# A change to a kernel

A Trainium2 kernel in Tile for eight cores. Each change is traced through the code before it is run; then its result is given, and at the end why.

## The inputs

From the reference program:

~~~python
D_MODEL = 1024
BATCH = 1
SEQ = 512
DEPTH = 1
DEC_BATCH = 1
DEC_SEQ = 1024
PAST_LEN = 128
D_MIX = D_MODEL
D_HYENA = D_MIX // 2
D_RET = D_MIX - D_HYENA
HYENA_ORDER = 2
N_RET_HEADS = 4
RET_HEAD_DIM = D_RET // N_RET_HEADS
RET_CHUNK = 128
D_FF = 2816
FILT_EMB = 33
FILT_BANDS = (FILT_EMB - 1) // 2
FILT_HIDDEN = 64
ROPE_BASE = 10000.0
NORM_EPS = 1e-6
HYENA_TARGET = 1e-2
FAST_DECAY_PCT = 0.3
SLOW_DECAY_PCT = 1.5
D_IN = (HYENA_ORDER + 1) * D_HYENA + 4 * D_RET
kernel_name = 'hybrid_hyena_retention_encoder'
~~~

The reference program's inputs, by name, type and shape, before any split over the cores:

~~~text
x_prompt: bfloat16 [1, 512, 1024]
x_sample: bfloat16 [1, 1024, 1024]
ffn1_pre_g: bfloat16 [1, 1024]
ffn1_w1: bfloat16 [1, 1024, 2816]
ffn1_w3: bfloat16 [1, 1024, 2816]
ffn1_w2: bfloat16 [1, 2816, 1024]
ffn1_post_g: bfloat16 [1, 1024]
mix_pre_g: bfloat16 [1, 1024]
w_in: bfloat16 [1, 1024, 3584]
short_w: bfloat16 [1, 3, 1536]
short_b: bfloat16 [1, 1536]
filt_w1: bfloat16 [1, 33, 64]
filt_b1: bfloat16 [1, 64]
filt_w2: bfloat16 [1, 64, 64]
filt_b2: bfloat16 [1, 64]
filt_w3: bfloat16 [1, 64, 64]
filt_b3: bfloat16 [1, 64]
filt_w4: bfloat16 [1, 64, 2048]
filt_freq: bfloat16 [1, 64]
hyena_bias: bfloat16 [1, 2, 512]
ret_log_decay_f: bfloat16 [1, 4]
ret_log_decay_b: bfloat16 [1, 4]
w_out: bfloat16 [1, 1024, 1024]
mix_post_g: bfloat16 [1, 1024]
ffn2_pre_g: bfloat16 [1, 1024]
ffn2_w1: bfloat16 [1, 1024, 2816]
ffn2_w3: bfloat16 [1, 1024, 2816]
ffn2_w2: bfloat16 [1, 2816, 1024]
ffn2_post_g: bfloat16 [1, 1024]
~~~

## The kernel

This version passes the check below. Parts that the changes do not touch are left out, as marked.

~~~python
import math
from contextlib import ExitStack
import ml_dtypes
import numpy as np
import concourse.bass as bass
import concourse.tile as tile
from concourse import mybir
from concourse.libnrt import ArmIdentity
from concourse.kernels.custom_comms.operand import get_peer_info
from concourse.kernels.custom_comms.mesh import (
    tile_mesh_allgather_device,
    tile_mesh_alltoall_device,
)
BF = mybir.dt.bfloat16
I32 = mybir.dt.int32
F32 = mybir.dt.float32
AF = mybir.ActivationFunctionType
OP = mybir.AluOpType
GROUPS = [list(range(8))]
EPS = 1e-6
D = 1024
FF = 2816
NFT = FF // 128
NT = 192
ALL8 = ("core_a", "core_b", "hbm")
MAGIC = 12582912.0
LNEXP = "natural_log_exp_and_others"
ACT = mybir.EngineType.Activation
def input_shard_spec():
    return {
        "x_prompt": (None, ALL8, None),
        "x_sample": (None, ALL8, None),
        "hyena_bias": (None, None, ALL8),
        "ret_log_decay_f": (None, ("core_a", "core_b")),
        "ret_log_decay_b": (None, ("core_a", "core_b")),
    }
def _bf(a):
    return np.ascontiguousarray(np.asarray(a, dtype=np.float32).astype(ml_dtypes.bfloat16))
def _f32(a):
    return np.ascontiguousarray(np.asarray(a, dtype=np.float32))
def _dft(L):
    H = L // 2
# ... lines 43 to 50 left out
    T = H // 128
    def pack(ms):
        a = np.stack(ms)
        return a.reshape(4, T, 128, H).transpose(2, 0, 1, 3).reshape(128, 4 * T * H)
    return pack([m[o] for o in order]), pack([m[o].T for o in order])
def _tables():
# ... lines 57 to 71 left out
        be = (np.cos(phi) - np.sin(phi)).reshape(-1, 128)
# ... lines 73 to 78 left out
    for j in range(6):
        L = 1024 if j < 4 else 512
# ... lines 81 to 113 left out
def kernel(tc, ins, outs):
    nc = tc.nc
    pid = nc.partition_id()
    PE, V, S, G, SP = nc.tensor, nc.vector, nc.scalar, nc.gpsimd, nc.sync
# ... lines 118 to 120 left out
    with order, stack, nc.allow_non_contiguous_dma(reason="small vectors"):
        P = stack.enter_context(tc.sbuf_pool(name="persist", bufs=1))
        W = stack.enter_context(tc.sbuf_pool(name="wts", bufs=8))
        N = stack.enter_context(tc.sbuf_pool(name="norm", bufs=2))
        psA = stack.enter_context(tc.psum_pool(name="psA", bufs=4))
        psM = stack.enter_context(tc.psum_pool(name="psM", bufs=3))
        psS = stack.enter_context(tc.psum_pool(name="psS", bufs=1))
        def mmt(shape, dt=F32):
            return psM.tile(shape, dt, name="mm", tag="m")
        def flt(shape, dt=F32):
            return psS.tile(shape, dt, name="fl", tag="s")
        def acct(shape):
            return psA.tile(shape, F32, name="acc", tag="a")
        def sst(shape=(128, NT)):
            return psS.tile(list(shape), F32, name="ss", tag="s")
        def wt(shape):
            return W.tile(shape, BF, name="w", tag="w")
        xs = P.tile([128, D], BF, name="xs", tag="xs")
        xp = P.tile([64, D], BF, name="xp", tag="xp")
        mats = P.tile([128, 768], BF, name="mats")
        ident, anti, swp, ones, mean10, mean7 = (mats[:, i * 128 : (i + 1) * 128] for i in range(6))
        A = stack.enter_context(tc.sbuf_pool(name="act", bufs=4))
        class Ffn:
            def __init__(self, nm, wt):
                self.wt = wt
                self.w1 = ins[nm + "_w1"][0].rearrange("(k p) f -> p k f", p=128)
                self.w3 = ins[nm + "_w3"][0].rearrange("(k p) f -> p k f", p=128)
                self.w2 = ins[nm + "_w2"][0].rearrange("(f p) d -> p f d", p=128)
                self.xg = self.rs = None
                self.Y = [acct([128, 2, NT]) for _ in range(4)]
                self.pend = []
                self.w = {}
            def down(self):
                f, a, w2c, j = self.pend.pop(0)
                for dk in range(8):
                    PE.matmul(
                        self.Y[dk // 2][:, dk % 2, :],
                        w2c[:, j, dk * 128 : (dk + 1) * 128],
                        a[:],
                        start=(f == 0 and dk % 2 == 0),
                        stop=(f == NFT - 1),
                        skip_group_check=True,
                    )
            def load(self, c, part):
                if part == 0:
                    self.w[c] = [self.wt([128, 8, 256]), self.wt([128, 8, 256]), self.wt([128, 2, D])]
                if part < 2:
                    src = (self.w1, self.w3)[part][:, :, c * 256 : (c + 1) * 256]
                else:
                    src = self.w2[:, 2 * c : 2 * c + 2, :]
                SP.dma_start(out=self.w[c][part][:], in_=src)
            def chunk(self, c):
                if c not in self.w:
                    for part in range(3):
                        self.load(c, part)
                for j in range(2):
                    self.tile(c, j)
            def tile(self, c, j):
                w1c, w3c, w2c = self.w[c]
                ps = mmt([128, 2, NT])
                for i, w in enumerate((w1c, w3c)):
                    for k in range(8):
                        PE.matmul(ps[:, i, :], w[:, k, j * 128 : (j + 1) * 128], self.xg[:, k, :], start=(k == 0), stop=(k == 7))
                t1 = A.tile([128, NT], F32, name="t1", tag="t1")
                V.tensor_tensor(t1[:], ps[:, 0, :], self.rs[:], OP.mult)
                s = A.tile([128, NT], BF, name="s", tag="s")
                S.activation(s[:], t1[:], AF.Silu)
                a = A.tile([128, NT], BF, name="a", tag="a")
                V.tensor_tensor(a[:], ps[:, 1, :], s[:], OP.mult)
                self.pend.append((2 * c + j, a, w2c, j))
                if len(self.pend) > 2:
                    self.down()
            def finish(self):
                preload(self.pend[-1][1])
                for dk in range(8):
                    for f, a, w2c, j in self.pend:
                        PE.matmul(
                            self.Y[dk // 2][:, dk % 2, :],
                            w2c[:, j, dk * 128 : (dk + 1) * 128],
                            a[:],
                            start=False,
                            stop=(f == NFT - 1),
                            skip_group_check=True,
                        )
        gst0 = P.tile([8, 128], BF, name="gst0")
        gst = P.tile([40, 128], BF, name="gst")
        gst2 = P.tile([16, 128], BF, name="gst2")
        brow = P.tile([1, 192], BF, name="brow")
        ctab = P.tile([128, 486], F32, name="ctab")
        rot = ctab[:, 0:384].rearrange("p (a b) -> p a b", a=2)
        coef, misc, sel = ctab[:, 384:420], ctab[:, 420:422], ctab[:, 422:486]
        lgt = P.tile([128, 2], BF, name="lgt")
        hbr = P.tile([1, 2, 64], BF, name="hbr")
        wst = ExitStack()
        W1 = wst.enter_context(tc.sbuf_pool(name="wts1", bufs=13))
        Q = wst.enter_context(tc.sbuf_pool(name="filt", bufs=1))
        win = Q.tile([128, 12, 64], F32, name="win")
        zf = Q.tile([66, 2, 768], BF, name="zf", tag="gp")
        fw1 = Q.tile([66, 128], BF, name="fw1")
        fw2 = Q.tile([128, 128], BF, name="fw2")
        fw3 = Q.tile([128, 128], BF, name="fw3")
        fw4 = Q.tile([128, 2, 256], BF, name="fw4")
        def wt1(shape):
            return W1.tile(shape, BF, name="w1", tag="w1")
# ... lines 225 to 232 left out
        epsb = P.tile([128, 1], F32, name="epsb")
        one1 = P.tile([128, 1], F32, name="one1")
        dum = P.tile([128, 1], F32, name="dum")
# ... lines 236 to 241 left out
        wz = P.tile([128, 512], BF, name="wz", tag="sq")
# ... lines 243 to 248 left out
        def later(out, in_):
            tiny.append((out, in_))
# ... lines 251 to 274 left out
        G.dma_start(out=ctab[:], in_=tab["ctab"][bass.ds(pid, 1), :, :].rearrange("o p a -> (o p) a"))
        G.dma_start(out=win[:], in_=tab["win"][bass.ds(pid, 1), :, :].rearrange("o p (a b) -> (o p) a b", a=12))
# ... lines 277 to 283 left out
        xT = P.tile([128, 8, NT], F32, name="xT")
        idf = P.tile([128, 128], F32, name="idf")
        onef = P.tile([128, 128], F32, name="onef")
        G.memset(onef[:], 1.0)
        G.tensor_copy(idf[:], ident)
        gT = P.tile([128, 72], F32, name="gT")
# ... lines 290 to 292 left out
        def rstd_row(out, x, floor):
            l = N.tile([128, NT], F32, name="ln", tag="ln")
            S.activation(l[:], x, AF.Ln, bias=floor)
            S.activation(out, l[:], AF.Exp, scale=-0.5)
        def preload(like):
            with tc.manual_schedule(engines={ACT}):
                S.copy(dum[0 : like.shape[0], :], like[:, 0:1])
                S.preload_act_table_set(LNEXP)
        def tok_sums(ss, sq, k):
            PE.matmul(ss[:], mean10, sq[:, k, :], start=(k == 0), stop=(k == 7))
        def rms(ss, tagn):
            rs = P.tile([128, NT], F32, name="rs" + tagn)
            es = P.tile([128, NT], F32, name="es" + tagn)
            rstd_row(rs[:], ss, epsb[:])
            V.tensor_scalar(es[:], ss, EPS, EPS, OP.add, OP.mult)
            return rs, es
        def first_norm():
            xg = P.tile([128, 8, NT], BF, name="xg1", tag="xg")
            sq = P.tile([128, 8, NT], BF, name="sq1", tag="sq")
            ss = sst()
            for k in range(8):
                ps = psA.tile([128, NT], BF, name="tp", tag="a") if k % 2 else mmt([128, NT], BF)
# ... lines 315 to 325 left out
        def prenorm(x, gcol, tagn):
            xg = P.tile([128, 8, NT], BF, name="xg" + tagn, tag="xg")
            sq = P.tile([128, 8, NT], BF, name="sq" + tagn, tag="sq")
# ... lines 329 to 338 left out
        def postnorm(Y, x, g, es, tagn):
            sq = P.tile([128, 8, NT], BF, name="sqp" + tagn, tag="sq")
# ... lines 341 to 347 left out
            sc = N.tile([128, NT], F32, name="sc", tag="sc")
            if es is not None:
                x2 = N.tile([128, NT], F32, name="x2", tag="x2")
# ... lines 351 to 354 left out
            for k in range(8):
                t = N.tile([128, NT], F32, name="t", tag="t")
# ... lines 357 to 360 left out
        lg = P.tile([128, 2], F32, name="lg")
        g05 = P.tile([128, 16], F32, name="g05")
        frq = P.tile([128, 1], F32, name="frq")
        bfr = P.tile([128, 3], F32, name="bfr")
        dsc = P.tile([128, 9, 64], BF, name="dsc")
        TS = P.tile([128, 1920], BF, name="TS", tag="xs")
        TP = P.tile([64, 960], BF, name="TP", tag="xp")
        KT = P.tile([128, 2, 2, 12, 64], BF, name="KT")
        FW = P.tile([128, 10240], BF, name="FW")
        def fview(t, T):
            base, H = (0, 512) if T == 4 else (8192, 256)
            return t[:, base : base + 4 * T * H].rearrange("p (m t h) -> p m t h", m=4, t=T)
        sdg = [wt([128, 6, 256]) for _ in range(2)]
        def side():
# ... lines 375 to 385 left out
            for s in range(9):
                G.tensor_scalar(dsc[:, s, :], sel[:], gT[:, 56 + s : 57 + s], None, OP.mult)
            src = [zf[:, 0, :], zf[:, 1, :]]
            h3 = None
            for li, w in enumerate((fw1, fw2, fw3)):
                yield
                y = Q.tile([128, 768], F32, name="fy", tag="fy")
                for c in range(2):
                    ps = flt([128, 384])
                    for i in range(2):
                        PE.matmul(ps[:], w[:], src[i][:, c * 384 : (c + 1) * 384], start=(i == 0), stop=(i == 1))
                    S.activation(y[:, c * 384 : (c + 1) * 384], ps[:], AF.Identity, bias=bfr[:, li : li + 1], scale=frq[:])
                kk = Q.tile([128, 768], F32, name="fk", tag="fk")
# ... lines 399 to 401 left out
                hi = Q.tile([128, 768], BF, name="fhi", tag="fhi%d" % (li % 2))
                if li < 2:
                    S.activation(kk[:], y[:], AF.Sin, scale=two_pi)
                    lo = Q.tile([128, 768], BF, name="flo", tag="flo")
                    S.activation(hi[:], y[:], AF.Sin, scale=two_pi)
                    V.tensor_tensor(lo[:], kk[:], hi[:], OP.subtract)
                    src = [hi[:], lo[:]]
                else:
                    S.activation(hi[:], y[:], AF.Sin, scale=two_pi)
                    h3 = hi
            yield
            hw = Q.tile([128, 12, 4, 64], BF, name="hw", tag="hw")
            ab = Q.tile([128, 12, 256], BF, name="ab", tag="ab")
            for j in range(6):
                if j == 3:
                    yield
                ps = flt([128, 2, 4, 64])
                PE.matmul(ps[:].rearrange("p a b c -> p (a b c)"), h3[:, j * 128 : (j + 1) * 128], fw4[:].rearrange("p a b -> p (a b)"), start=True, stop=True)
# ... lines 420 to 424 left out
            for (j0, j1, sc) in ((0, 8, 1.0 / 4096), (8, 12, 1.0 / 2048)):
                yield
                ss = sst((128, 2))
                for u in range(2):
# ... lines 429 to 437 left out
                rn = Q.tile([128, 2], F32, name="rn", tag="rn")
                V.reciprocal(rn[:], ss[:])
                V.tensor_scalar(rn[:], rn[:], sc, None, OP.mult)
                dgr = Q.tile([128, 256], F32, name="dgr", tag="dgr")
# ... lines 442 to 445 left out
                rnw = Q.tile([128, 256], F32, name="rnw", tag="rnw")
# ... lines 447 to 452 left out
                V.memset(row[:, :, 1, :], 0.0)
            yield
            gp = Q.tile([128, 12, 2, 2, 64], BF, name="gp", tag="gp")
            hv = hw[:].rearrange("p j (o d) c -> p j o d c", d=2)
# ... lines 457 to 463 left out
        for c in range(11):
            if c + 4 < 11:
                for part in range(3):
                    ffn1.load(c + 4, part)
            if c == 6:
                for i in range(5):
                    SP.dma_start(out=FW[:, i * 2048 : (i + 1) * 2048], in_=tab["dft_f"][:, i * 2048 : (i + 1) * 2048])
            for j in range(2):
                ffn1.tile(c, j)
                if c >= 1:
                    next(steps, None)
        for _ in steps:
            pass
        ffn1.finish()
        postnorm(ffn1.Y, xT, g05[:, 0:8], es1[:], "1")
        xg2, rs2, es2 = prenorm(xT, 16, "2")
        for (T, j0, kt0) in ((4, 0, 0), (2, 4, 8)):
            fv = fview(FW, T)
            for eo in range(2):
                for kt in range(T):
                    ps = mmt([128, 2, 2, 128])
                    for pm in range(2):
                        for nt in range(T):
                            PE.matmul(
                                ps[:, pm].rearrange("p a b -> p (a b)"),
                                fv[:, 2 * pm + eo, nt, kt * 128 : (kt + 1) * 128],
                                sdg[(eo + pm) % 2][:, j0 + nt, :],
                                start=(nt == 0),
                                stop=(nt == T - 1),
                            )
                    ki = kt0 + eo * T + kt
                    m = A.tile([128, 2, 192], F32, name="mk", tag="mk", bufs=2)
                    S.mul(m[:, 0, 0:128], ps[:, 1, 0], coef[:, 3 * ki + 1 : 3 * ki + 2])
                    S.mul(m[:, 1, 0:128], ps[:, 1, 1], coef[:, 3 * ki + 2 : 3 * ki + 3])
                    for ri in range(2):
                        V.scalar_tensor_tensor(
                            KT[:, ri, :, ki, :],
                            ps[:, 0, ri].rearrange("p (o c) -> p o c", o=2),
                            coef[:, 3 * ki + ri : 3 * ki + ri + 1],
                            m[:, ri, 0:128].rearrange("p (o c) -> p o c", o=2),
                            OP.mult,
                            OP.add,
                        )
        wst.close()
        mst = ExitStack()
        M = mst.enter_context(tc.sbuf_pool(name="mix", bufs=1, reuse_waits="tile"))
        IW = M.tile([128, 10240], BF, name="IW")
        win_ = ins["w_in"][0].rearrange("(k p) c -> p k c", p=128)
        sendH = M.tile([128, 8, 576], BF, name="sendH", tag="c1")
        recvH = M.tile([128, 8, 576], BF, name="recvH", tag="c2")
        rs2b = rs2[:].unsqueeze(1).broadcast_to([128, 2, NT])
        xst = ExitStack()
        WX = xst.enter_context(tc.sbuf_pool(name="wtsx", bufs=7, reuse_waits="tile"))
        def win_cols(c0):
            if 1536 <= c0 < 1536 + 7 * 256:
                w = WX.tile([128, 8, 256], BF, name="wx", tag="wx")
            else:
                w = wt([128, 8, 256])
            SP.dma_start(out=w[:], in_=win_[:, :, c0 : c0 + 256])
            return w
        def proj(w, j):
            ps = acct([128, NT])
            for k in range(8):
                PE.matmul(ps[:], w[:, k, j * 128 : (j + 1) * 128], xg2[:, k, :], start=(k == 0), stop=(k == 7))
            return ps
        hw_ = [win_cols(c * 256) for c in range(6)]
        for i in range(5):
            SP.dma_start(out=IW[:, i * 2048 : (i + 1) * 2048], in_=tab["dft_i"][:, i * 2048 : (i + 1) * 2048])
        rw = [win_cols(1536 + c * 256) for c in range(8)]
        for m in range(12):
            ps = proj(hw_[m // 2], m % 2)
            pr = m % 4
            V.tensor_tensor(
                sendH[:, 2 * pr : 2 * pr + 2, (m // 4) * NT : (m // 4 + 1) * NT],
                ps[:].unsqueeze(1).broadcast_to([128, 2, NT]),
                rs2b,
                OP.mult,
            )
        tile_mesh_alltoall_device(tc, recvH[:], sendH[:], replica_groups=GROUPS)
        nlb = A.tile([128, 1], F32, name="nlb", tag="nlb", bufs=1)
        V.tensor_scalar(nlb[:], lg[:, 1:2], -1.0, None, OP.mult)
        for (tl, np_, w, off, sh, col) in ((TS, 128, 960, 896, 64, 0), (TP, 64, 960, 448, 32, 1)):
            m = misc[0:np_, col : col + 1]
            bb = A.tile([128, 2], F32, name="bb", tag="bb%d" % col, bufs=1)
            V.tensor_scalar(bb[:, 0:1], lg[:, 0:1], misc[:, col : col + 1], None, OP.mult)
            V.tensor_scalar(bb[:, 1:2], nlb[:], misc[:, col : col + 1], None, OP.mult)
            a0, a1 = off - sh, off + np_
            for c0 in range(0, tl.shape[1], 960):
                io = W.tile([128, 1024], F32, name="io", tag="w")
                io = io[0:np_, 0:960]
                G.iota(io, [[1, 960]], base=c0 - off, channel_multiplier=-1, allow_small_or_imprecise_dtypes=True)
                e0, e1 = min(max(a0 - c0, 0), 960), min(max(a1 - c0, 0), 960)
                o = tl[:, c0 : c0 + 960]
                if e0 > 0:
                    S.activation(o[:, 0:e0], io[:, 0:e0], AF.Exp, scale=nlb[0:np_, :], bias=bb[0:np_, 1:2])
                if e1 < 960:
                    S.activation(o[:, e1:960], io[:, e1:960], AF.Exp, scale=lg[0:np_, 0:1], bias=bb[0:np_, 0:1])
                if e1 > e0:
                    d = A.tile([128, 2, 192], F32, name="dd", tag="mk", bufs=2)
                    d1, d2 = d[0:np_, 0, 0 : e1 - e0], d[0:np_, 1, 0 : e1 - e0]
                    V.tensor_scalar(d1, io[:, e0:e1], m, 0.0, OP.add, OP.max)
                    V.tensor_scalar(d2, io[:, e0:e1], m, 0.0, OP.add, OP.min)
                    V.tensor_scalar(d2, d2, nlb[0:np_, :], None, OP.mult)
                    V.scalar_tensor_tensor(d1, d1, lg[0:np_, 0:1], d2, OP.mult, OP.add)
                    S.activation(o[:, e0:e1], d1, AF.Exp)
        sendR = M.tile([128, 8, 640], BF, name="sendR", tag="c3")
        recvR = M.tile([128, 8, 640], BF, name="recvR")
        G.memset(sendR[64:128, :, 512:640], 0.0)
        rt = M.tile([128, 4, NT], F32, name="rt", tag="rt")
        V.tensor_tensor(rt[:, 0], rot[:, 0], rs2[:], OP.mult)
        V.tensor_tensor(rt[:, 1], rot[:, 1], rs2[:], OP.mult)
        for i in range(2):
            V.scalar_tensor_tensor(rt[:, 2 + i], rt[:, i], 128.0**-0.5, rs2[:], OP.mult, OP.mult)
        def rot_in(qk, h):
            ps = proj(rw[2 * qk + h // 2], h % 2)
            ab2 = A.tile([128, 2, NT], BF, name="rab", tag="rab", bufs=3)
            V.tensor_tensor(ab2[:], ps[:].unsqueeze(1).broadcast_to([128, 2, NT]), rt[:, 2 * qk : 2 * qk + 2], OP.mult)
            return ab2
        def rot_out(qk, h, ab2):
            ps2 = mmt([128, NT])
            PE.matmul(ps2[:], ident, ab2[:, 0], start=True, stop=False)
            PE.matmul(ps2[:], swp, ab2[:, 1], start=False, stop=True)
            if qk == 0:
                S.copy(sendR[:, 2 * h : 2 * h + 2, 0:64], ps2[:, 0:128].rearrange("p (a b) -> p a b", a=2))
                S.copy(sendR[:, 2 * h : 2 * h + 2, 64:96], ps2[:, 128:192].rearrange("p (a b) -> p a b", a=2))
            else:
                S.copy(sendR[:, 2 * h : 2 * h + 2, 192:384], ps2[:].unsqueeze(1).broadcast_to([128, 2, NT]))
        prev = None
        for qk in range(2):
            for h in range(4):
                cur = (qk, h, rot_in(qk, h))
                if prev:
                    rot_out(*prev)
                prev = cur
        rot_out(*prev)
        wv = rw[4:6]
        for (o, n, c0, np_) in ((0, 128, 384, 128), (128, 64, 512, 64)):
            ps = mmt([128, 512])
            for hh in range(2):
                for k in range(8):
                    PE.matmul(
                        ps[0:np_, hh * 256 : hh * 256 + 256], xg2[:, k, o : o + n], wv[hh][:, k, :], start=(k == 0), stop=(k == 7)
                    )
            for pr in range(2):
                S.copy(
                    sendR[0:np_].rearrange("p (h a) f -> p h a f", a=2)[:, :, pr, c0 : c0 + 128],
                    ps[0:np_, :].rearrange("p (h e) -> p h e", h=4),
                )
        for h in range(4):
            ps = proj(rw[6 + h // 2], h % 2)
            t1 = A.tile([128, NT], F32, name="t1", tag="t1")
            V.tensor_tensor(t1[:], ps[:], rs2[:], OP.mult)
            S.activation(sendR[:, 2 * h : 2 * h + 2, 96:160], t1[:, 0:128].rearrange("p (a b) -> p a b", a=2), AF.Silu)
            S.activation(sendR[:, 2 * h : 2 * h + 2, 160:192], t1[:, 128:192].rearrange("p (a b) -> p a b", a=2), AF.Silu)
        tile_mesh_alltoall_device(tc, recvR[:], sendR[:], replica_groups=GROUPS)
        wo = []
        wout = ins["w_out"][0].rearrange("(k p) d -> p k d", p=128)
        for i in range(4):
            w = wt([128, 2, D])
            SP.dma_start(out=w[:], in_=wout[:, 2 * i : 2 * i + 2, :])
            wo.append(w)
        xst.close()
        H = mst.enter_context(tc.sbuf_pool(name="hy", bufs=1, reuse_waits="tile"))
        uA = M.tile([128, 2, 3, 772], BF, name="uA", tag="c1")
        uS, uP = uA[:, :, :, 0:514], uA[:, :, :, 514:772]
        rv = recvH[:].rearrange("p r (i t) -> p r i t", i=3)
        for (t, Hf, o, n) in ((uS, 512, 0, 128), (uP, 256, 128, 64)):
            G.memset(t[:, :, :, 0:1], 0.0)
            G.tensor_copy(t[:, 0, :, Hf + 1], rv[:, 4, :, o])
            G.tensor_copy(t[:, 1, :, Hf + 1], rv[:, 3, :, o + n - 1])
            for i in range(3):
                V.tensor_copy(t[:, 0, i, 1 : Hf + 1].rearrange("p (r a) -> p r a", r=4), rv[:, 0:4, i, o : o + n])
                c = i * NT + o
                back = recvH[:, 7:3:-1, c + n - 1 : c - 1 : -1] if c > 0 else recvH[:, 7:3:-1, c + n - 1 :: -1]
                V.tensor_copy(t[:, 1, i, 1 : Hf + 1].rearrange("p (r a) -> p r a", r=4), back)
        Z = M.tile([128, 12, 192], BF, name="Z")
        sendY = M.tile([128, 8, NT], BF, name="sendY", tag="c3")
        recvY = M.tile([128, 8, NT], BF, name="recvY", tag="c2")
        sendO = M.tile([128, 8, 96], BF, name="sendO")
        recvO = M.tile([128, 8, 96], BF, name="recvO")
        def shortconv(T):
            u = uS if T == 4 else uP
            z0 = 0 if T == 4 else 8
            for ab_ in range(2):
                for i0 in range(0, T, 2):
                    ps = mmt([128, 2, 192])
                    for i in (i0, i0 + 1):
                        pv = ps[:, i - i0]
                        PE.matmul(pv, ones[0:1, :], brow[:], start=(i == i0), stop=False, skip_group_check=True)
                        for s in range(3):
                            b = i * 128 + (s if ab_ == 0 else 2 - s)
                            for i3 in range(3):
                                PE.matmul(
                                    pv[:, i3 * 64 : i3 * 64 + 64],
                                    u[:, ab_, i3, b : b + 128],
                                    dsc[:, 3 * i3 + s, :],
                                    start=False,
                                    stop=(s == 2),
                                    skip_group_check=True,
                                )
                    z = z0 + ab_ * T + i0
                    S.copy(Z[:, z : z + 2, :], ps[:])
        def fold(T, a, b):
            sd = H.tile([128, 2, T, 64], BF, name="sd", tag="sdz%d" % T)
            V.tensor_tensor(sd[:, 0], a, b, OP.add)
            V.tensor_tensor(sd[:, 1], a, b, OP.subtract)
            return sd
        def hyena(T, sd):
            z0, kt0 = (0, 0) if T == 4 else (8, 8)
            fv, iv = fview(FW, T), fview(IW, T)
            psum = acct if T == 4 else flt
            for o in range(2):
                pk = []
                both = flt([128, 2, 2 * T, 64]) if T == 2 else None
                for pm in range(2):
                    ps = both[:, pm] if T == 2 else acct([128, 2 * T, 64])[:]
                    for eo in range(2):
                        for kt in range(T):
                            for nt in range(T):
                                PE.matmul(
                                    ps[:, eo * T + kt, :],
                                    fv[:, 2 * pm + eo, nt, kt * 128 : (kt + 1) * 128],
                                    sd[:, (eo + pm) % 2, nt, :],
                                    start=(nt == 0),
                                    stop=(nt == T - 1),
                                )
                    if T == 4:
                        b = H.tile([128, 2 * T, 64], BF, name="pm", tag="pm%d" % pm)
                        S.copy(b[:], ps)
                        pk.append(b[:])
                        yield
                if T == 2:
                    b = H.tile([128, 2, 2 * T, 64], BF, name="pmb", tag="pmb")
                    S.copy(b[:], both[:])
                    pk = [b[:, 0], b[:, 1]]
                    yield
                kr, ki = KT[:, 0, o, kt0 : kt0 + 2 * T, :], KT[:, 1, o, kt0 : kt0 + 2 * T, :]
                t = H.tile([128, 4, 2 * T, 64], BF, name="tk", tag="tk%d" % T, bufs=1)
                y = H.tile([128, 2, 2 * T, 64], BF, name="yk", tag="yk%d" % T, bufs=1)
                V.tensor_tensor(t[:, 0], pk[0], kr, OP.mult)
                V.tensor_tensor(t[:, 3], pk[0], ki, OP.mult)
                if T == 4:
                    yield
                V.tensor_tensor(t[:, 1], pk[1], ki, OP.mult)
                V.tensor_tensor(y[:, 0], t[:, 0], t[:, 1], OP.add)
                V.tensor_tensor(t[:, 2], pk[1], kr, OP.mult)
                V.tensor_tensor(y[:, 1], t[:, 2], t[:, 3], OP.subtract)
                yield
                ps = psum([128, 2, T, 64])
                n = 0
                for pm in range(2):
                    for sa in range(2):
                        eo = (sa + pm) % 2
                        for nt in range(T):
                            for kt in range(T):
                                PE.matmul(
                                    ps[:, sa, nt, :],
                                    iv[:, 2 * pm + eo, kt, nt * 128 : (nt + 1) * 128],
                                    y[:, pm, eo * T + kt, :],
                                    start=(n == 0),
                                    stop=(pm == 1 and kt == T - 1),
                                    skip_group_check=True,
                                )
                                n += 1
                e = H.tile([128, T, 64], BF, name="ev", tag="ev%d" % T)
                S.copy(e[:], ps[:, 0])
                yield
                yy = H.tile([128, 2, T, 64], BF, name="yy", tag="yy%d" % T)
                V.tensor_tensor(yy[:, 0], ps[:, 1], e[:], OP.add)
                V.scalar_tensor_tensor(yy[:, 1], ps[:, 1], -1.0, e[:], OP.mult, OP.add)
                yv = yy[:].rearrange("p a t c -> p (a t) c")
                gate = Z[:, z0 : z0 + 2 * T, 64 * (o + 1) : 64 * (o + 2)]
                if o == 0:
                    zz = H.tile([128, 2 * T, 64], BF, name="zz", tag="zz%d" % T)
                    V.tensor_tensor(zz[:], yv, gate, OP.mult)
                    sd = fold(T, zz[:, 0:T], zz[:, T : 2 * T])
                else:
                    zz = H.tile([128, 2 * T, 2, 64], BF, name="zd", tag="zd%d" % T, bufs=1)
                    for u in range(2):
                        V.tensor_tensor(zz[:, :, u, :], yv, gate, OP.mult)
                yield
            if T == 2:
                both = flt([128, 2, 2, 128])
            for ab_ in range(2):
                ps = acct([128, 4, 128])[:] if T == 4 else both[:, ab_]
                for i in range(T):
                    PE.matmul(
                        ps[:, i if ab_ == 0 else T - 1 - i, :],
                        zz[:, ab_ * T + i].rearrange("p a b -> p (a b)"),
                        ident if ab_ == 0 else anti,
                        start=True,
                        stop=True,
                    )
                if T == 4:
                    S.copy(sendY[:, 4 * ab_ : 4 * ab_ + 4, 0:128], ps)
            if T == 2:
                S.copy(sendY[:, :, 128:192], both[:].rearrange("p a i (r t) -> p (a i r) t", r=2))
            yield
        class Ret:
            def __init__(self, T):
                big = T == 4
                self.n, self.kv = (64, 128) if big else (32, 64)
                self.q0, self.k0, self.v0 = (0, 192, 384) if big else (64, 320, 512)
                self.g0, self.c0 = (96, 0) if big else (160, 64)
                self.tab = TS if big else TP
                self.big = big
                self.sc, self.sm = {}, {}
                self.o = None
            def score(self, r):
                n, kv = self.n, self.kv
                ps = flt([kv, 8, n]) if not self.big and r % 2 else mmt([kv, 8, n])
                PE.matmul(ps[:], recvR[:, r, self.k0 : self.k0 + kv], recvR[:, :, self.q0 : self.q0 + n], start=True, stop=True)
                self.sc[r] = ps
            def mask(self, r):
                n, kv = self.n, self.kv
                sm = H.tile([kv, 8, n], BF, name="sm", tag="sm%d" % n, bufs=3)
                c0 = (7 - r) * kv
                m = self.tab[:, c0 : c0 + 8 * kv].rearrange("p (a b) -> p a b", b=kv)[:, :, 0:n]
                src = self.sc.pop(r)
                if r % 2:
                    b = H.tile([kv, 8, n], BF, name="sb", tag="sb%d" % n, bufs=2)
                    S.copy(b[:], src[:])
                    src = b
                V.tensor_tensor(sm[:], src[:], m, OP.mult)
                self.sm[r] = sm
            def out(self, r):
                if self.o is None:
                    self.o = mmt([128, 8 * self.n])
                PE.matmul(
                    self.o[:],
                    recvR[0 : self.kv, r, self.v0 : self.v0 + 128],
                    self.sm.pop(r)[:].rearrange("p a b -> p (a b)"),
                    start=(r == 0),
                    stop=(r == 7),
                )
            def square(self):
                n = self.n
                self.sq = H.tile([128, 8 * n], BF, name="rsq", tag="rsq%d" % n)
                S.activation(self.sq[:], self.o[:], AF.Square)
            def norm(self):
                n = self.n
                ss = flt([128, 8 * n])
                PE.matmul(ss[:], mean7, self.sq[:], start=True, stop=True)
                self.sd = rsd[:, 0:512] if self.big else rsd[:, 512:768]
                S.activation(self.sd, ss[:], AF.Ln, bias=epsb[:])
                S.activation(self.sd, self.sd, AF.Exp, scale=-0.5)
            def gate(self):
                n = self.n
                og = H.tile([128, 8 * n], BF, name="rog", tag="rog%d" % n)
                V.tensor_tensor(og[:], self.o[:], self.sd, OP.mult)
                V.tensor_tensor(
                    sendO[:, :, self.c0 : self.c0 + n],
                    og[:].rearrange("p (a b) -> p a b", a=8),
                    recvR[:, :, self.g0 : self.g0 + n],
                    OP.mult,
                )
        rsd = M.tile([128, 768], F32, name="rsd", tag="rt")
        yR = M.tile([128, 4, NT], BF, name="yR")
        yT = M.tile([128, 4, NT], BF, name="yT")
        with tc.manual_schedule(engines={mybir.EngineType.PE, mybir.EngineType.DVE, ACT}):
            sds = {}
            for T in (4, 2):
                shortconv(T)
                z0 = 0 if T == 4 else 8
                sds[T] = fold(T, Z[:, z0 : z0 + T, 0:64], Z[:, z0 + T : z0 + 2 * T, 0:64])
                if T == 4:
                    preload(sendR[:, 0, 96:192])
            h4, h2 = hyena(4, sds[4]), hyena(2, sds[2])
            rS, rP = Ret(4), Ret(2)
            do = {"4": lambda: next(h4), "2": lambda: next(h2)}
            plan = (
                "4 4 s0 s1 2 4 4 m0 m1 2 o0 s2 4 o1 s3 m2 4 m3 2 o2 s4 4 4 2 m4 o3 s5 2 4 4 m5 o4 s6 2 4 m6 o5 s7 4 2 4 m7 2 2 "
            )
            for w in plan.split():
                if w in do:
                    do[w]()
                else:
                    {"s": rS.score, "m": rS.mask, "o": rS.out}[w[0]](int(w[1]))
            tile_mesh_alltoall_device(tc, recvY[:], sendY[:], replica_groups=GROUPS)
            rP.score(0)
            rP.score(1)
            rS.out(6)
            rS.out(7)
            rP.mask(0)
            rS.square()
            rP.mask(1)
            rP.score(2)
            rS.norm()
            rP.mask(2)
            for r in range(3, 8):
                rP.score(r)
                rP.out(r - 3)
                rP.mask(r)
            rS.gate()
            for r in range(5, 8):
                rP.out(r)
            rP.square()
            rP.norm()
            V.tensor_copy(yT[0:64], recvY[0:64].rearrange("p (k a) f -> p k a f", a=2)[:, :, 0, :])
            V.tensor_copy(yT[64:128], recvY[64:128].rearrange("p (k a) f -> p k a f", a=2)[:, :, 1, :])
            rP.gate()
            tile_mesh_alltoall_device(tc, recvO[:], sendO[:], replica_groups=GROUPS)
            ry = recvO[:].rearrange("p (h a) f -> p h a f", a=2)
            for (o, n, c0) in ((0, 64, 0), (64, 32, 128)):
                V.tensor_copy(yR[:, :, c0 : c0 + 2 * n].rearrange("p h (a b) -> p h a b", a=2), ry[:, :, :, o : o + n])
            Y2 = [acct([128, 2, NT]) for _ in range(4)]
            for k, dk in [(k, dk) for k in range(4) for dk in range(8)] + [(k, dk) for dk in range(8) for k in range(4, 8)]:
                PE.matmul(
                    Y2[dk // 2][:, dk % 2, :],
                    wo[k // 2][:, k % 2, dk * 128 : (dk + 1) * 128],
                    yT[:, k, :] if k < 4 else yR[:, k - 4, :],
                    start=(k == 0 and dk % 2 == 0),
                    stop=(k == 7),
                    skip_group_check=True,
                )
        mst.close()
        F = stack.enter_context(tc.sbuf_pool(name="fin", bufs=1, reuse_waits="tile"))
        postnorm(Y2, xT, gT[:, 24:32], None, "m")
        xg3, rs3, es3 = prenorm(xT, 32, "3")
        ffn2 = Ffn("ffn2", wt)
        ffn2.xg, ffn2.rs = xg3, rs3
        xts = F.tile([128, D], F32, name="xts")
        xtp = F.tile([64, D], F32, name="xtp")
        est = F.tile([128, 2], F32, name="est")
        ep = sst((128, 2))
        PE.transpose(ep[:, 0:1], es3[0:1, 0:128], idf[0:1, 0:1])
        PE.transpose(ep[0:64, 1:2], es3[0:1, 128:192], idf[0:1, 0:1])
        V.tensor_copy(est[:, 0:1], ep[:, 0:1])
        V.tensor_copy(est[0:64, 1:2], ep[0:64, 1:2])
        for c in range(11):
            ffn2.chunk(c)
            if c < 2:
                ps = flt([128, 512])
                for k in range(4):
                    PE.transpose(ps[:, k * 128 : (k + 1) * 128], xT[:, 4 * c + k, 0:128], idf[:])
                V.tensor_copy(xts[:, c * 512 : (c + 1) * 512], ps[:])
                ps = flt([64, 512])
                for k in range(4):
                    PE.transpose(ps[:, k * 128 : (k + 1) * 128], xT[:, 4 * c + k, 128:192], idf[:])
                S.copy(xtp[:, c * 512 : (c + 1) * 512], ps[:])
        ffn2.finish()
        home = {(a.node_id_4, a.logical): a.pa for a in (ArmIdentity(k, n=512) for k in range(512))}
        sF = F.tile([128, D], BF, name="sF")
        pF = F.tile([64, D], BF, name="pF")
        oS = F.tile([128, 8, D], BF, name="oS")
        oP = F.tile([64, 8, D], BF, name="oP")
        for r in range(8):
            V.tensor_scalar(oS[:, r, :], xts[:], 0.0, None, OP.mult)
            S.mul(oP[:, r, :], xtp[:], 0.0)
        Y, gl = ffn2.Y, g05[:, 8:16]
        gY = P.tile([128, 8, NT], BF, name="gY", tag="xg")
        sqf = P.tile([128, 8, NT], BF, name="sqf", tag="sq")
        ssf = sst((128, 2))
        for b in range(4):
            S.activation(sqf[:, 2 * b : 2 * b + 2, :], Y[b][:], AF.Square)
            for k in (2 * b, 2 * b + 1):
                if k in (3, 7):
                    S.activation(gY[:, k, :], Y[b][:, k % 2, :], AF.Copy, scale=gl[:, k : k + 1])
                else:
                    V.tensor_scalar(gY[:, k, :], Y[b][:, k % 2, :], gl[:, k : k + 1], None, OP.mult)
                PE.matmul(ssf[:, 0:1], sqf[:, k, 0:128], mean10[:, 0:1], start=(k == 0), stop=(k == 7), skip_group_check=True)
                PE.matmul(ssf[0:64, 1:2], sqf[:, k, 128:192], mean10[:, 0:1], start=False, stop=(k == 7), skip_group_check=True)
        scf = F.tile([128, 2], F32, name="scf")
        for i, n in ((0, 128), (1, 64)):
            V.tensor_tensor(scf[0:n, i : i + 1], ssf[0:n, i : i + 1], est[0:n, i : i + 1], OP.add)
            S.activation(scf[0:n, i : i + 1], scf[0:n, i : i + 1], AF.Ln)
            S.activation(scf[0:n, i : i + 1], scf[0:n, i : i + 1], AF.Exp, scale=-0.5)
        with tc.collective(replica_groups=GROUPS, shared_outs=[oS[:], oP[:]], sems=3) as cc:
            pieces = []
            for h in range(2):
                psf = mmt([128, 512], BF)
                for k in range(4):
                    PE.transpose(psf[:, k * 128 : (k + 1) * 128], gY[:, 4 * h + k, 0:128], ident)
                c = slice(h * 512, (h + 1) * 512)
                V.scalar_tensor_tensor(sF[:, c], psf[:], scf[:, 0:1], xts[:, c], OP.mult, OP.add)
                pieces.append((oS, sF, h * 512, (h + 1) * 512))
            ppf = mmt([64, D], BF)
            for k in range(8):
                PE.transpose(ppf[:, k * 128 : (k + 1) * 128], gY[:, k, 128:192], ident)
            V.scalar_tensor_tensor(pF[:], ppf[:], scf[0:64, 1:2], xtp[:], OP.mult, OP.add)
            pieces.append((oP, pF, 0, D))
            for arm in tc.SwitchCoreId([mybir.EngineType.Pool], n=512):
                r = arm.logical % 8
                me = (arm.node_id_4, arm.logical)
                to = get_peer_info(arm.pa, home[(arm.node_id_4, arm.logical - r)])
                for i, (o, src, c0, c1) in enumerate(pieces):
                    cc.remote_dma(
                        o[:, r, c0:c1], src[:, c0:c1], remote_sem=cc.sems[i],
                        pid=to.peer_pid, routing_id=to.peer_routing_id, dma_engine_mask=to.peer_dma_mask,
                    )
                if r == 0:
                    inc = 0
                    for q in range(8):
                        src_pa = home[(arm.node_id_4, arm.logical + q)]
                        inc += get_peer_info(src_pa, arm.pa).peer_dma_mask.bit_count()
                    for i, (o, src, c0, c1) in enumerate(pieces):
                        cc.wait_inc(cc.sems[i], inc, acquire=[o[:, :, c0:c1]])
        ov = outs[1][0].rearrange("(r p) d -> p r d", p=128)
        for h in range(2):
            SP.dma_start(out=ov[:, :, h * 512 : (h + 1) * 512], in_=oS[:, :, h * 512 : (h + 1) * 512])
        SP.dma_start(out=outs[0][0].rearrange("(r p) d -> p r d", p=64), in_=oP[:])
~~~

## The check

Each version is built for the chip and then run in the instruction-level simulator with its race detector on. The run must end, and the outputs must be finite and agree with the reference within bounds. A version can fail by a data race, a semaphore race, a deadlock, NaN or inf, wrong values, a read of memory that it has not written, or a refusal by the build. The simulator fills memory that was never written with NaN and refuses most reads of bytes that still belong to an earlier tile. Tile gives a tile its slot at its first write; tiles of one tag take their slots in the order in which the code first writes them, while other ready work may be reordered; a deadlock over slots is found when the kernel is built.

## Change 1, to the kernel above

~~~diff
--- before.py
+++ after.py
@@ -663,6 +663,7 @@
                                 )
                     z = z0 + ab_ * T + i0
                     S.copy(Z[:, z : z + 2, :], ps[:])
+                    yield
         def fold(T, a, b):
             sd = H.tile([128, 2, T, 64], BF, name="sd", tag="sdz%d" % T)
             V.tensor_tensor(sd[:, 0], a, b, OP.add)
@@ -780,11 +781,13 @@
                 c0 = (7 - r) * kv
                 m = self.tab[:, c0 : c0 + 8 * kv].rearrange("p (a b) -> p a b", b=kv)[:, :, 0:n]
                 src = self.sc.pop(r)
+                eng = V
                 if r % 2:
+                    eng = G
                     b = H.tile([kv, 8, n], BF, name="sb", tag="sb%d" % n, bufs=2)
                     S.copy(b[:], src[:])
                     src = b
-                V.tensor_tensor(sm[:], src[:], m, OP.mult)
+                eng.tensor_tensor(sm[:], src[:], m, OP.mult)
                 self.sm[r] = sm
             def out(self, r):
                 if self.o is None:
@@ -821,19 +824,24 @@
         yR = M.tile([128, 4, NT], BF, name="yR")
         yT = M.tile([128, 4, NT], BF, name="yT")
         with tc.manual_schedule(engines={mybir.EngineType.PE, mybir.EngineType.DVE, ACT}):
-            sds = {}
-            for T in (4, 2):
-                shortconv(T)
-                z0 = 0 if T == 4 else 8
-                sds[T] = fold(T, Z[:, z0 : z0 + T, 0:64], Z[:, z0 + T : z0 + 2 * T, 0:64])
-                if T == 4:
-                    preload(sendR[:, 0, 96:192])
-            h4, h2 = hyena(4, sds[4]), hyena(2, sds[2])
+            first = lambda T, z: fold(T, Z[:, z : z + T, 0:64], Z[:, z + T : z + 2 * T, 0:64])
+            for _ in shortconv(4):
+                pass
+            sc2 = shortconv(2)
+            next(sc2)
+            h4 = hyena(4, first(4, 0))
+            preload(sendR[:, 0, 96:192])
+            next(h4)
+            next(h4)
+            next(sc2)
             rS, rP = Ret(4), Ret(2)
+            rS.score(0)
+            rS.score(1)
+            next(h4)
+            next(h4)
+            h2 = hyena(2, first(2, 8))
             do = {"4": lambda: next(h4), "2": lambda: next(h2)}
-            plan = (
-                "4 4 s0 s1 2 4 4 m0 m1 2 o0 s2 4 o1 s3 m2 4 m3 2 o2 s4 4 4 2 m4 o3 s5 2 4 4 m5 o4 s6 2 4 m6 o5 s7 4 2 4 m7 2 2 "
-            )
+            plan = "m0 m1 4 2 o0 s2 o1 s3 m3 4 2 m2 4 4 2 o2 s4 o3 s5 m5 4 4 2 m4 4 2 o4 s6 o5 s7 m7 4 2 m6 4 2 o6 o7 2 2"
             for w in plan.split():
                 if w in do:
                     do[w]()
@@ -842,21 +850,23 @@
             tile_mesh_alltoall_device(tc, recvY[:], sendY[:], replica_groups=GROUPS)
             rP.score(0)
             rP.score(1)
-            rS.out(6)
-            rS.out(7)
+            rS.square()
             rP.mask(0)
-            rS.square()
             rP.mask(1)
             rP.score(2)
+            rP.score(3)
+            rP.mask(2)
+            rP.mask(3)
             rS.norm()
-            rP.mask(2)
-            for r in range(3, 8):
-                rP.score(r)
-                rP.out(r - 3)
-                rP.mask(r)
-            rS.gate()
-            for r in range(5, 8):
+            for r in range(0, 8, 2):
                 rP.out(r)
+                rP.out(r + 1)
+                if r < 4:
+                    for q in (r + 4, r + 5):
+                        rP.score(q)
+                        rP.mask(q)
+                if r == 2:
+                    rS.gate()
             rP.square()
             rP.norm()
             V.tensor_copy(yT[0:64], recvY[0:64].rearrange("p (k a) f -> p k a f", a=2)[:, :, 0, :])
~~~

### Trace

1. The hunks, in order.
 - `shortconv` gains a `yield` at the indentation of `S.copy(Z[...])`, so it becomes a generator. It touches Z and PSUM tag "m".
 - `mask` gets `eng = V`, or `eng = G` for odd r. The product into `sm` (tags sm64/sm32, 3 slots) from `sb` (2 slots) and the table moves to Pool for odd r.
 - The preamble is rewritten: `first`, manual `next` calls, early `rS.score(0)` and `rS.score(1)`, and `preload` placed after the first fold.
 - There is a new `plan`, which now contains o6 and o7.
 - The tail after the recvY all-to-all puts square ahead of mask 0, issues scores and masks 0 to 3 ahead, and has a pairwise loop with the gate at r == 2.

2. `shortconv` trips. With T=4, ab_ is 0,1 and i0 is 0,2, giving 4 yields, and `for _ in shortconv(4): pass` drains them. With T=2, i0 is 0 only, giving 2 yields; Z rows 8:10 come from the first `next(sc2)` and 10:12 from the second. Is Z complete at each fold? `first(4, 0)` reads rows 0:8 after the drain. `first(2, 8)` reads 8:12 and is evaluated after both `next(sc2)` calls. No code follows the last yield, so nothing is lost. The slices equal the removed `z0` forms.

3. Yields of `hyena`. T=4 yields twice in pm, then once after the first products, after y, after e, and after the gate: 6 per o, plus 1 final, 13. There are four before the plan, and the plan's "4" tokens number 1, 1, 2, 2, 1, 1, 1 = 9. The total is 13. T=2 yields 4 per o plus 1, 9; the plan's "2" tokens are seven after 4s plus two at the end, 9. So no StopIteration occurs, and all of sendY is written before its all-to-all.

4. Order of rS. Scores are s0 to s7, masks 0,1,3,2,5,4,7,6, outs 0 to 7. Every `sc.pop(r)` follows its score and every `sm.pop(r)` its mask: m3 follows s3, o2 and o3 follow m2, m5 follows s5, o4 follows m4, o7 follows m7. The accumulation still starts at r=0 and stops at r=7, in its own full bank [128, 512] fp32.

5. Tag "m" (3 slots) in the plan. The odd sc tiles are released by ACT copies and the even ones by V's masks, placed earlier. s0 and s1 hold two slots and o0 opens `rS.o` in the third. s2 takes the place of s0 (released by m0 on V); s3 that of s1 (released by the ACT copy of m1). s4 follows m2, s5 follows m3, s6 follows m4, s7 follows m5. Each release is earlier in its engine's order and depends on nothing later on PE.

6. Tag "s" (1 slot) in the plan. `hyena(2)` holds its inverse `flt` tile from yield 3 to the `yy` reads of yield 4. Does another `flt` come between? rS scores use `mmt` because `not self.big` is False, and hyena(4) uses `acct`. Between those yields the plan has only m, o, s and 4 tokens. The last `both` follows the second gate. Nothing intrudes.

7. sm64 slots in write order 0,1,3,2,5,4,7,6. sm0, sm1, sm3 fill three; sm2 needs o0; sm5 needs o1; sm4 needs o2 or o3, both already issued; sm7 and sm6 need o2 to o5, all issued before. sb64: copy 5 needs Pool's read in m1, copy 7 that in m3. Neither Pool read depends on those copies.

8. Pool operands. `eng.tensor_tensor(sm[:], src[:], m, OP.mult)` on G has `src = b`, an SBUF bf16 tile copied by ACT. m is a slice of TS or TP in SBUF, and sm is SBUF. The Trainium skill's PSUM page forbids GpSimd any PSUM operand; odd r always replaces the PSUM source by b first, so none arrives. Table index: r=0 gives c0=896, end 1920 for TS; r=7 gives 0. For TP the end is 448+512=960. All are in bounds.

9. Who orders the Pool writes? Program order among Q7 cores is no barrier, as the GPSIMD page warns. Here Pool reads b from ACT and tables from ACT, and PE reads sm; each is a cross-engine edge that Tile tracks and waits on. One Pool mask does not read what another wrote. The shared port with V delays but does not alter data.

10. Tail, where four masks precede the first out. sm32 has 3 slots; mask(3) writes sm3 and must wait for sm0, freed by `rP.out(0)`, which the code issues later. Is that a cycle? PE before out(0) has score(3) and the `ss` matmul of `rS.norm`. score(3) in tag "s" needs score(1) read by the ACT copy of mask(1); `ss` needs score(3) read by the ACT copy of mask(3). That copy writes sb3, the second of two sb slots, so it needs no Pool work. out(0) needs sm0 from V and an "m" slot: rS.o holds one, and scores 0 and 2 are freed by V masks 0 and 2. So out(0) runs while Pool's mask(3) waits, and then Pool proceeds. Nothing that PE, V or ACT has to issue up to out(0) needs sm3, so Pool's blocked write does not keep out(0) from running. The wait is satisfiable.

11. Loop trips. r=0: out(0), out(1); score(4) takes the third "m" slot; mask(4) on V needs sm1, freed by out(1). score(5) uses "s", freed by Ln on ACT; the sb copy of mask(5) needs Pool's mask(1). sm5 waits for out(2) on Pool. r=2: out(2); out(3) needs sm3, satisfied through out(0); score(6) takes the slot freed by mask(4); mask(6) needs sm3, freed by out(3). score(7) needs mask(5)'s copy; mask(7)'s copy needs Pool's mask(3); then `rS.gate`. sm7 on Pool needs out(4), which lies in r=4 and needs only sm4. r=4: out(4), out(5). r=6: out(6), out(7). No wait leads back.

12. Does the collective share Pool's queue? The recvY exchange could stand on Pool ahead of rP's odd masks. Its sends need sendY, whose last copy follows o7 and therefore m7 in every order. Its arrival needs peers' sends of sendY, which need no rP mask. Cores cannot wait in a ring there. sendO comes after `rP.gate`, hence after all masks.

13. Remaining moves. `rS.square` reads `self.o` after out(7), now in the plan; `rS.gate` follows `rS.norm`, and rP's half of rsd is columns 512:768, disjoint. `preload` still precedes Ln and Exp; only copies and Square come between. Early scores read recvR, whose all-to-all was issued before. New concurrent PSUM readers have separate tiles in separate banks.

14. Forecast. No fault was found. The riskiest new access is Pool's sm3 write in the tail, issued ahead of the out that frees its slot; `S.copy(b[:], src[:])` closes it by freeing score(3) without Pool, so PE reaches `rP.out(0)`. The remaining doubt is how the builder treats that slot inversion. The version should pass.

Verdict before the run: it passes the check (chance of passing: 82 in 100).

### Result

The version passed the check.

## Why change 1 passed

A near version deadlocked:

~~~text
concourse.bass_interp.DeadlockException: Deadlock detected!
Tile w_2845 (needed by I-2848, InstDMACopy from kernel.py::171) is waiting for a slot of tag 'w' (without tag= or offset=, a tile's tag is its name) of pool 'wts' (bufs=8); all of that tag's slots are held by w_1875, w_1877, w_1879, w_1881, w_2780, w_2781, w_2782, w_2844.
Tile fl_2558 (needed by I-2559, InstMatmult from kernel.py::809) is waiting for a slot of tag 's' of pool 'psS' (bufs=1); all of that tag's slots are held by fl_2556.
If the tiles on a line above must be live at the same time, raise bufs= for their tag or give some of them another tag.
[cut]
~~~

From that version to this one:

~~~diff
--- before.py
+++ after.py
@@ -856,7 +856,7 @@
             rP.score(2)
             rP.score(3)
-            rS.norm()
             rP.mask(2)
             rP.mask(3)
+            rS.norm()
             for r in range(0, 8, 2):
                 rP.out(r)
~~~

The easiest place to break is PSUM tag "s", one slot in `psS` (`bufs=1`). For rP, odd scores and the `ss` tile of `norm` all use `flt`. The change issues `rP.score(3)` early, so that tile holds the slot until `S.copy(b[:], src[:])` of mask(3) has read it. PE, DVE and ACT follow the written order under `manual_schedule`. With `rP.mask(3)` written before `rS.norm()`, ACT makes that copy first; the slot is freed, the `ss` matmul runs, then Ln.

The near version wrote `rS.norm()` before both masks. `ss` then waited for the copy of mask(3), the copy stood behind Ln on ACT, and Ln waited for `ss`: a cycle. The message shows fl_2558, needed by a matmul, waiting for tag 's' held by fl_2556. The message places that matmul at kernel.py::809; counted on from the hunk that puts `c0` of `mask` at line 781, line 809 is `PE.matmul(ss[:], mean7, ...)` in `norm`, so fl_2558 is `ss`. The numbers leave room for one instruction between the two tiles, and in the near version the `flt` tile made directly before that `ss` is score(3) of rP, so fl_2556 is score(3). The w_2845 line likely follows from PE being stuck.

The kernel before the change also ran norm before mask(2), but there score(3) came after norm, and the slot had been freed by the copy of mask(1).

The rule, that a one-slot tag passes on only after its last reader and that, under a manual schedule, that reader must not stand behind the new tile's reader on the same engine, comes from the code and the message. Tile found it while building, so no program reached a chip.

The trace in hindsight. The forecast was right. Step 10 decided it: "`ss` needs score(3) read by the ACT copy of mask(3)", and that copy takes the second sb slot and needs no Pool work. Recounted: 13 and 9 yields, 9 plan tokens each of "4" and "2", sm32's fourth write waiting for out(0), and table ends 1920 and 960 all agree with the code. Step 14 names Pool's sm3 write as the riskiest access, yet closes it with the very copy whose order the near version broke. Step 12 rests on the body of the all-to-all helper, which is not printed. The pass settles the doubt about slot inversion on Pool for the build and simulator; a chip run is not run.

To carry over. When a change issues a producer earlier into a one-slot PSUM tag under a manual schedule, check that the read freeing that slot is written, on its engine, before any instruction that depends on the tag's next tile.
